# A change to a kernel

A Trainium2 kernel in Tile. Each change is traced through the code before it is run; then its result is given, and at the end why.

## The inputs

From the reference program:

~~~python
D_MODEL = 1024
BATCH = 1
SEQ = 1024
DEPTH = 1
GRID_W = 64
WIN_H_MAX = 8
WIN_W = 16
ATTN_HEADS = 8
ATTN_HEAD_DIM = 64
ATTN_WIDTH = ATTN_HEADS * ATTN_HEAD_DIM
DN_HEADS = 4
DN_HEAD_DIM = 128
DN_WIDTH = DN_HEADS * DN_HEAD_DIM
DN_CONV = 5
DN_CHUNK = 64
D_MIX = ATTN_WIDTH + DN_WIDTH
IN_COLS = 3 * ATTN_WIDTH + 4 * DN_WIDTH + 4 * DN_HEADS
N_GROUPS = 8
EXPERTS_PER_GROUP = 8
N_EXPERTS = N_GROUPS * EXPERTS_PER_GROUP
TOP_K_IN_GROUP = 2
D_EXPERT = D_MODEL // 4
MOE_BLOCK = 256
EPS = 1e-6
kernel_name = 'hybrid_na_gdn_hmoe_block'
_drawn_inputs = setup_inputs
def setup_inputs(seed: int = 0) -> dict:
    key = jax.random.key(seed)
    ks = jax.random.split(key, 24)
    f32 = jnp.float32
    nrm = lambda k, shape, s: jax.random.normal(k, shape, f32) * s
    gain = lambda k, shape: 1.0 + 0.01 * jax.random.normal(k, shape, f32)
    L = DEPTH
    dt = jnp.exp(jax.random.uniform(ks[9], (L, 2, DN_HEADS), f32, np.log(1e-3), np.log(1e-1)))
    return {
        'x': nrm(ks[0], (BATCH, SEQ, D_MODEL), 1.0),
        'ln1_g': gain(ks[1], (L, D_MODEL)),
        'w_in': nrm(ks[2], (L, D_MODEL, IN_COLS), D_MODEL ** -0.5),
        'attn_q_norm_g': gain(ks[3], (L, ATTN_HEAD_DIM)),
        'attn_k_norm_g': gain(ks[4], (L, ATTN_HEAD_DIM)),
        'attn_rpb': nrm(ks[5], (L, ATTN_HEADS, 2 * WIN_H_MAX - 1, 2 * WIN_W - 1), 0.1),
        'attn_out_norm_g': gain(ks[6], (L, ATTN_WIDTH)),
        'dn_conv_w': nrm(ks[7], (L, DN_CONV, 3 * DN_WIDTH), DN_CONV ** -0.5),
        'dn_a_log': jnp.log(jax.random.uniform(ks[8], (L, 2, DN_HEADS), f32, 1.0, 16.0)),
        'dn_dt_bias': dt + jnp.log(-jnp.expm1(-dt)),
        'dn_out_norm_g': gain(ks[10], (L, DN_HEAD_DIM)),
        'w_out': nrm(ks[11], (L, D_MIX, D_MODEL), D_MIX ** -0.5),
        'ln2_g': gain(ks[12], (L, D_MODEL)),
        'router_group_w': nrm(ks[13], (L, D_MODEL, N_GROUPS), D_MODEL ** -0.5),
        'router_group_b': nrm(ks[14], (L, N_GROUPS), 0.01),
        'router_expert_w': nrm(ks[15], (L, D_MODEL, N_EXPERTS), D_MODEL ** -0.5),
        'router_expert_b': nrm(ks[16], (L, N_EXPERTS), 0.01),
        'expert_w_gate': nrm(ks[17], (L, N_EXPERTS, D_MODEL, D_EXPERT), D_MODEL ** -0.5),
        'expert_w_up': nrm(ks[18], (L, N_EXPERTS, D_MODEL, D_EXPERT), D_MODEL ** -0.5),
        'expert_w_down': nrm(ks[19], (L, N_EXPERTS, D_EXPERT, D_MODEL), D_EXPERT ** -0.5),
    }
def setup_inputs(seed=0):
    import zlib
    import numpy as np
    out = dict(_drawn_inputs(seed))
    spreads = {}
    factors = {'ln1_g': 3.419,
     'attn_q_norm_g': 5.32,
     'attn_k_norm_g': 5.974,
     'attn_out_norm_g': 5.575,
     'dn_out_norm_g': 6.419,
     'ln2_g': 4.292,
     'router_group_b': 5.399,
     'router_expert_b': 6.69}
    for name, (base, spread) in spreads.items():
        noise = np.random.default_rng([zlib.crc32(name.encode()), seed]).standard_normal(out[name].shape)
        drawn = base * np.exp(spread * noise) if base else spread * noise
        out[name] = __import__('jax').numpy.asarray(drawn.astype(out[name].dtype))
    for name, factor in factors.items():
        out[name] = (out[name] * factor).astype(out[name].dtype)
    return out
~~~

## The kernel

This version passes the check below. Parts that the changes do not touch are left out, as marked.

~~~python
from contextlib import ExitStack
import concourse.bass as bass
import concourse.tile as tile
from concourse import mybir
from concourse.masks import make_identity
from concourse._compat import with_exitstack
F32 = mybir.dt.float32
F32R = mybir.dt.float32r
I32 = mybir.dt.int32
U32 = mybir.dt.uint32
AF = mybir.ActivationFunctionType
OP = mybir.AluOpType
BF16 = mybir.dt.bfloat16
AX = mybir.AxisListType
PSUM = bass.MemoryType.PSUM
DRAM = bass.MemoryType.DRAM
P = 128
S = 1024
D = 1024
NT = S // P
NK = D // P
AH, AD = 8, 64
DH, DD = 4, 128
CH = 64
NCH = S // CH
EPS = 1e-6
NEG = -1.0e30
CAP = 64
OOB = 65536.0
MW = 12
KC0 = (0, 8, 24, 32)
@with_exitstack
def tile_layer(ctx, tc, a, out, dbg=None):
    nc = tc.nc
    pe, act, dve, pool, sp = nc.tensor, nc.scalar, nc.vector, nc.gpsimd, nc.sync
    def dump(name, t):
        if dbg and name in dbg:
            sp.dma_start(dbg[name], t)
    cst = ctx.enter_context(tc.tile_pool(name="cst", bufs=1))
    dram = ctx.enter_context(tc.tile_pool(name="scr", bufs=1, space=DRAM))
    ident = cst.tile([P, P], F32, name="ident")
    make_identity(nc, ident)
    mhalf = cst.tile([P, 32], F32, name="mhalf")
    pool.memset(mhalf, -0.5)
    def rsqrt(dst, src):
        n = src.shape[1]
        pool.tensor_tensor(dst, src, mhalf[:, :n], op=OP.pow)
    mix = ExitStack()
    psF = mix.enter_context(tc.tile_pool(name="psF", bufs=3, space=PSUM))
    prj = ExitStack()
    hpool = prj.enter_context(tc.tile_pool(name="hpool", bufs=1))
    h_hi = hpool.tile([P, NK, S], F32R, name="h_hi")
    h_lo = hpool.tile([P, NK, S], F32R, name="h_lo")
    lng = ExitStack()
    dnp = lng.enter_context(tc.tile_pool(name="dnp", bufs=1, side="right"))
    qkT = dnp.tile([P, 2, DH, S], F32, name="qkT")
    wpl = prj.enter_context(tc.tile_pool(name="wpl", bufs=2))
    psP = ExitStack()
    psB = psP.enter_context(tc.tile_pool(name="psB", bufs=5, space=PSUM, side="right"))
    def load_split(src, cols):
        hi = wpl.tile([P, NK, 256], F32R, name="w_hi")[:, :, :cols]
        lo = wpl.tile([P, NK, 256], F32R, name="w_lo")[:, :, :cols]
        for k in range(0, NK, 2):
            raw = wpl.tile([P, 2, 256], F32, name="w_raw")[:, :, :cols]
            sp.dma_start(raw, src[:, k:k + 2])
            act.activation(hi[:, k:k + 2], raw, AF.Copy)
            dve.tensor_sub(lo[:, k:k + 2], raw, hi[:, k:k + 2].bitcast(F32))
        return hi, lo
    def mm3(dst, st, mv):
        n = len(st)
        for i in range(n):
            (sh, sl), (mh, ml) = st[i], mv[i]
            pe.matmul(dst, sh, mh, start=(i == 0), stop=False)
            pe.matmul(dst, sh, ml, start=False, stop=False)
            pe.matmul(dst, sl, mh, start=False, stop=(i == n - 1))
    e0 = ExitStack()
    xp = e0.enter_context(tc.tile_pool(name="xp", bufs=8, side="right"))
    xs = e0.enter_context(tc.tile_pool(name="xs", bufs=2, side="right"))
    ln1 = cst.tile([P, NK], F32, name="ln1")
    ss = cst.tile([P, 3, NT], F32, name="ss")
    hn = []
    for t in range(NT):
        xt = xp.tile([P, D], F32, name="xt")
        (sp if t % 2 == 0 else act).dma_start(xt, a["x"][t * P:(t + 1) * P, :])
        if t == 3:
            act.dma_start(ln1, a["ln1"])
        hn.append(xt)
    for t in range(NT):
        xt = hn[t]
        sq = xs.tile([P, D], F32, name="sq")
# ... lines 91 to 97 left out
        if t % 4 == 3:
            t0 = t - 3
            for k in range(NK):
                pt = psB.tile([P, 4, P], F32, name="pB")
# ... lines 102 to 106 left out
                dve.scalar_tensor_tensor(h_lo[:, k, t0 * P:(t0 + 4) * P], pf, ln1[:, k:k + 1], hi.bitcast(F32),
                                         op0=OP.mult, op1=OP.subtract)
    e0.close()
    onesm = cst.tile([P, P], F32, name="onesm")
    pool.memset(onesm, 1.0)
    blk = dnp.tile([P, 2, 64], F32, name="blk")
# ... lines 113 to 115 left out
    sel = dnp.tile([P, 2, P], F32, name="sel")
# ... lines 117 to 119 left out
    tri = dnp.tile([P, 2, 64], F32, name="tri")
# ... lines 121 to 125 left out
    i64 = dnp.tile([P, 64], F32, name="i64")
    dve.tensor_copy(i64[0:64, :], ident[0:64, 0:64])
    dve.tensor_copy(i64[64:128, :], ident[64:128, 64:128])
    ag = dnp.tile([P, 2, DH], F32, name="ag")
# ... lines 130 to 132 left out
    convw = dnp.tile([P, 12, 5], F32, name="convw")
    act.dma_start(convw, a["convw"])
    qkg = cst.tile([P, 2], F32, name="qkg")
# ... lines 136 to 138 left out
    cv = dnw.enter_context(tc.tile_pool(name="cv", bufs=2))
    nat = dnw.enter_context(tc.tile_pool(name="nat", bufs=2))
    dabT = cv.tile([64, S], F32, name="acc")
    whi, wlo = load_split(a["w_dab"], 64)
    for n in range(2):
        pd = psF.tile([P, 512], F32, name="pA")
# ... lines 145 to 148 left out
    gt = dnp.tile([P, 10, NCH, DH], F32, name="gt")
    X, T1, T2, BETA, G, GC, EGC, DL, C1, C2 = (gt[:, i] for i in range(10))
    egl = dnp.tile([P, 2, NCH, DH], F32, name="egl")
    nE = dnp.tile([P, NCH, DH], F32, name="nE")
    def gates():
        pg = psB.tile([P, 512], F32, name="pB")
# ... lines 155 to 181 left out
        pc = psB.tile([P, 512], F32, name="pB")
# ... lines 183 to 193 left out
    k_d = dram.tile([S, DH, DD], F32, name="k_d")
    v_d = dram.tile([S, DH, DD], F32, name="v_d")
    SA_d = dram.tile([P, NCH, DH, 2, CH], F32, name="SA_d")
    kq = cst.tile([P, 4, NT, DH], F32, name="kq")
    cq = cst.tile([P, 3, NT, DH], F32, name="cq")
    KSS, QSS, NK1, RK = (kq[:, i] for i in range(4))
    def dn_mm(m, wsp):
        whi, wlo = (v[:, :, (m % 2) * P:(m % 2) * P + P] for v in wsp)
        raw = cv.tile([P, S + 4], F32, name="raw")
        pool.memset(raw[:, 0:2], 0.0)
        pool.memset(raw[:, S + 2:S + 4], 0.0)
        for n in range(2):
            pd = psF.tile([P, 512], F32, name="pA")
            mm3(pd, [(whi[:, k, :], wlo[:, k, :]) for k in range(NK)],
                [(h_hi[:, k, n * 512:(n + 1) * 512], h_lo[:, k, n * 512:(n + 1) * 512]) for k in range(NK)])
            act.activation(raw[:, 2 + n * 512:2 + (n + 1) * 512], pd, AF.Copy)
        return raw
    def dn_conv(m, raw):
        sec, h = divmod(m, 4)
        acc = cv.tile([P, S], F32, name="acc")
        act.activation(acc, raw[:, 0:S], AF.Copy, scale=convw[:, m, 0:1])
        for t in range(1, 5):
            dve.scalar_tensor_tensor(acc, raw[:, t:t + S], convw[:, m, t:t + 1], acc, op0=OP.mult, op1=OP.add)
        dst = qkT[:, sec, h, :] if sec < 2 else acc
        act.activation(dst, acc, AF.Silu)
        return dst
    def dn_turn(m, dst):
        sec, h = divmod(m, 4)
        for t in range(0, NT, 4):
            pt = psB.tile([P, 4, P], F32, name="pB")
            for j in range(4):
                pe.transpose(pt[:, j, :], dst[:, (t + j) * P:(t + j + 1) * P], ident)
            if sec < 2:
                sq = nat.tile([P, 4, P], F32, name="sq")
                act.activation(sq, pt, AF.Square)
                dve.tensor_reduce((KSS, QSS)[sec][:, t:t + 4, h], sq, axis=AX.X, op=OP.add)
            if sec != 1:
                nt = nat.tile([P, 4, P], F32, name="nt")
# ... lines 232 to 237 left out
    dcp = dec.enter_context(tc.tile_pool(name="dcp", bufs=1, side="right"))
    dc2 = dec.enter_context(tc.tile_pool(name="dc2", bufs=2, side="right"))
    de = dcp.tile([P, NCH, DH, CH], F32, name="de")
    def decay(n):
        dg = dc2.tile([P, 8, CH], F32, name="dg")
        gcb = GC[:, n:n + 2, :].rearrange("p n h -> p (n h)")[:, :, None].to_broadcast([P, 8, CH])
        pool.tensor_tensor(dg, i64[:, None, :].to_broadcast([P, 8, CH]), gcb, op=OP.mult)
        pr = psB.tile([P, 8, CH], F32, name="pB")
# ... lines 246 to 254 left out
    def norms():
# ... lines 256 to 259 left out
        prk = psB.tile([P, 512], F32, name="pB")
# ... lines 261 to 268 left out
    def chunk_mats(n):
        dve.tensor_tensor(de[:, n:n + 2], de[:, n:n + 2], C1[:, n:n + 2, :, None].to_broadcast([P, 2, DH, CH]), op=OP.mult)
        cm = dc2.tile([P, 2, DH, 2, CH], F32, name="cm")
        for j in range(2):
            pG = psB.tile([P, DH, 2, CH], F32, name="pB")
            for hh in range(DH):
                for d in range(2):
                    c0 = step(d, n + j) * CH
                    pe.matmul(pG[d * 64:(d + 1) * 64, hh], qkT[:, 0, hh, c0:c0 + CH], qkT[:, :, hh, c0:c0 + CH],
                              start=True, stop=True)
            dve.tensor_tensor(cm[:, j], pG, de[:, n + j, :, None, :].to_broadcast([P, DH, 2, CH]), op=OP.mult)
        pool.dma_start(SA_d[:, n:n + 2], cm)
# ... lines 281 to 303 left out
    dn_turn(11, last)
    dec.close()
    dnw.close()
    npool = prj.enter_context(tc.tile_pool(name="npool", bufs=2, reuse_waits="tile"))
    z_d = dram.tile([S, DH * DD], F32, name="z_d")
    av_d = dram.tile([S, AH * AD], F32, name="av_d")
    q_d = dram.tile([2, P, 2, 2, 2, S // 2], F32, name="q_d")
    kk_d = dram.tile([2, P, 2, 2, S], F32, name="kk_d")
    border = (2, 3, 0, 1, 6, 4, 7, 5)
    def nat_mm(tp, wsp):
        pd = psF.tile([P, 2, 256], F32, name="pA")
        for j in range(2):
            tk = slice((2 * tp + j) * P, (2 * tp + j + 1) * P)
            mm3(pd[:, j], [(h_hi[:, k, tk], h_lo[:, k, tk]) for k in range(NK)],
                [(wsp[0][:, k, :], wsp[1][:, k, :]) for k in range(NK)])
        return pd
    def nat_out(b, tp, pd):
        kind, half = divmod(b, 2)
        ev = npool.tile([P, 2, 256], F32, name="ev")
        act.activation(ev, pd, AF.Copy)
        dst = (z_d, av_d)[kind][tp * 256:(tp + 1) * 256, half * 256:(half + 1) * 256]
        act.dma_start(dst.rearrange("(j p) c -> p j c", p=P), ev)
    def nat_norm(pd):
        pv = pd.rearrange("p j (h e) -> p (j h) e", e=AD)
        qn = npool.tile([P, 8, AD], F32, name="qn")
        rs = npool.tile([P, 3, 8], F32, name="rsn")
        act.activation(qn, pv, AF.Square)
        dve.tensor_reduce(rs[:, 0], qn, axis=AX.X, op=OP.add)
        dve.tensor_scalar(rs[:, 1], rs[:, 0], 1.0 / AD, EPS, op0=OP.mult, op1=OP.add)
        rsqrt(rs[:, 2], rs[:, 1])
        dve.tensor_tensor(qn, pv, rs[:, 2, :, None].to_broadcast([P, 8, AD]), op=OP.mult)
        return qn
    def nat_turn(b, tp, qn):
        kind, half = divmod(b, 2)
        pt = psF.tile([P, 2, 2, P], F32, name="pA")
        for j in range(2):
            for c in range(2):
                dst = pt[:, c, j]
                if kind == 2:
                    dst = pt[:, c].rearrange("p j t -> p (j t)").rearrange("p (w r x) -> p r w x", w=4, r=4)[:, 2 * j:2 * j + 2]
                pe.transpose(dst, qn[:, j * 4 + c * 2:j * 4 + c * 2 + 2].rearrange("p h e -> p (h e)"), ident)
        gain = qkg[:, kind - 2:kind - 1]
        pf = pt.rearrange("p c j t -> p c (j t)")
        ev = npool.tile([P, 2, 2, 256], F32, name="ev2")
        act.activation(ev[:, 0].bitcast(F32R), pf, AF.Copy, scale=gain)
        dve.scalar_tensor_tensor(ev[:, 1], pf, gain, ev[:, 0], op0=OP.mult, op1=OP.subtract)
        if kind == 3:
            pool.dma_start(kk_d[half].rearrange("p i c t -> p (i c) t")[:, :, tp * 256:(tp + 1) * 256],
                           ev.rearrange("p i c t -> p (i c) t"))
        else:
            dst = q_d[half, :, tp // 2].rearrange("p i c (w y) -> p (i c w) y", w=4)
            pool.dma_start(dst[:, :, tp % 2 * 64:tp % 2 * 64 + 64], ev.rearrange("p i c (w y) -> p (i c w) y", w=4))
    ws = {b: load_split(a["w_nat"][b], 256) for b in border[:2]}
    scn = ExitStack()
    X_d = dram.tile([2, P, 2, 32, 32], F32, name="X_d")
    T_d = dram.tile([P, NCH, DH, CH], F32, name="T_d")
    NH = NCH * DH
    Sv = SA_d.rearrange("(d b r) n h s (e c) -> s d b e (n h) r c", d=2, b=2, e=2)[0]
    inv = ExitStack()
    cbp = inv.enter_context(tc.tile_pool(name="cbp", bufs=1, side="right"))
    cb = cbp.tile([P, NH, 32], F32, name="cb")
    pool.dma_start(cb[0:32], Sv[0, 0, 1].rearrange("m r c -> r m c"))
    pool.dma_start(cb[96:128], Sv[1, 1, 0].rearrange("m r c -> r m c"))
    with tc.tile_pool(name="sy", bufs=1, side="right") as sy:
        sa = sy.tile([P, 2, 32, 32], F32, name="sa")
        sf = sy.tile([P, 2, 32, 32], F32, name="sf")
        xt = sy.tile([P, 2, 32, 32], F32, name="xt")
        tmp = sy.tile([P, 512], F32, name="tmp")
# ... lines 372 to 387 left out
    with tc.tile_pool(name="ty", bufs=1, side="right") as ty:
        TT = ty.tile([P, NH, CH], F32, name="TT")
        XdT = ty.tile([P, NH, 32], F32, name="XdT")
        wt = ty.tile([P, NH, 32], F32, name="wt")
        pool.memset(TT[32:64, :, 0:32], 0.0)
        pool.memset(TT[64:96, :, 32:64], 0.0)
        for m0, m1 in ((0, 16), (16, 64)):
            for d in range(2):
                for b in range(2):
                    p0 = d * 64 + b * 32
                    pool.dma_start(TT[p0:p0 + 32, m0:m1, b * 32:b * 32 + 32],
                                   X_d[d, d * 64 + m0:d * 64 + m1, b].rearrange("m p q -> p m q"))
                    sp.dma_start(XdT[p0:p0 + 32, m0:m1], X_d[1 - d, d * 64 + m0:d * 64 + m1, b].rearrange("m p q -> p m q"))
        for g in range(4):
            ms = range(g * 16, g * 16 + 16)
            gs = slice(g * 16, g * 16 + 16)
            pw = psB.tile([P, 16, 32], F32, name="pB")
            for m in ms:
                pe.matmul(pw[32:64, m % 16], cb[0:32, m], XdT[0:32, m], start=True, stop=True)
                pe.matmul(pw[64:96, m % 16], cb[96:128, m], XdT[96:128, m], start=True, stop=True)
            act.activation(wt[32:64, gs], pw[32:64], AF.Copy)
            dve.tensor_copy(wt[64:96, gs], pw[64:96])
            px = psB.tile([P, 16, 32], F32, name="pB")
            for m in ms:
                pe.matmul(px[0:32, m % 16], wt[32:64, m], TT[32:64, m, 32:64], start=True, stop=True)
                pe.matmul(px[96:128, m % 16], wt[64:96, m], TT[64:96, m, 0:32], start=True, stop=True)
            act.activation(TT[0:32, gs, 32:64], px[0:32], AF.Copy, scale=-1.0)
            dve.tensor_scalar(TT[96:128, gs, 0:32], px[96:128], -1.0, None, op0=OP.mult)
            pool.dma_start(T_d[:, g * 4:g * 4 + 4], TT[:, gs].rearrange("p (n h) c -> p n h c", h=DH))
    inv.close()
    psP.close()
    on_d = dram.tile([2, S, DH * DD], F32, name="on_d")
    sc1 = scn.enter_context(tc.tile_pool(name="sc1", bufs=1, side="right"))
    sc2 = scn.enter_context(tc.tile_pool(name="sc2", bufs=2, side="right"))
    psK = scn.enter_context(tc.tile_pool(name="psK", bufs=1, space=PSUM, side="right"))
    hf = [slice(d * 64, d * 64 + 64) for d in range(2)]
    atb = [sc1.tile([P, 2, DH, 2, CH], F32, name=f"at{i}") for i in range(2)]
    wb = [sc1.tile([P, DH, 2, DD], F32, name=f"w{i}") for i in range(2)]
# ... lines 426 to 429 left out
    for n in range(NCH):
        ch = [slice(step(d, n) * CH, step(d, n) * CH + CH) for d in range(2)]
        kn = sc2.tile([P, DH, DD], F32, name="kn")
        vn = sc2.tile([P, DH, DD], F32, name="vn")
        at, w = atb[n % 2], wb[n % 2]
# ... lines 435 to 440 left out
        kd = sc2.tile([P, DH, DD], F32, name="kd")
# ... lines 442 to 444 left out
        else:
            r = sc2.tile([P, DH, DD], F32, name="r")
            pk = psK.tile([P, DH, DD], F32, name="pk")
# ... lines 448 to 451 left out
        pw = psK.tile([P, DH, DD], F32, name="pw")
# ... lines 453 to 457 left out
        if n < NCH - 1:
            sn = sc2.tile([P, DH, 2, DD], F32, name="sn")
            for g in range(0, DH, 2):
                ps = psK.tile([P, 2, 2, DD], F32, name=f"ps{g}")
# ... lines 462 to 464 left out
                    dve.tensor_copy(sn[:, g:g + 2], ps)
                else:
                    pool.tensor_tensor(sn[:, g:g + 2], st[:, g:g + 2],
                                       egl[:, :, n, g:g + 2].rearrange("p d h -> p h d")[:, :, :, None].to_broadcast([P, 2, 2, DD]),
                                       op=OP.mult)
                    dve.tensor_tensor(sn[:, g:g + 2], ps, sn[:, g:g + 2], op=OP.add)
        o = sc2.tile([P, DH, DD], F32, name="o")
        if n > 0:
            po = psK.tile([P, DH, DD], F32, name="po")
            for h in range(DH):
                for d in range(2):
                    pe.matmul(po[hf[d], h], qkT[:, 1, h, ch[d]], st[:, h, d], start=True, stop=True)
                act.activation(o[:, h], po[:, h], AF.Copy, scale=EGC[:, n, h:h + 1])
        po = psK.tile([P, DH, DD], F32, name="po")
        for h in range(DH):
            for d in range(2):
                pe.matmul(po[hf[d], h], at[hf[d], 0, h, d], w[hf[d], h, d], start=True, stop=True)
        if n == 0:
            dve.tensor_copy(o, po)
        else:
            dve.tensor_tensor(o, po, o, op=OP.add)
        for d in range(2):
            pool.dma_start(on_d[d, ch[d]], o[hf[d]].rearrange("p h e -> p (h e)"))
        if n < NCH - 1:
            st = sn
    todo = []
    for bi, b in enumerate(border):
        if bi + 1 < len(border) and border[bi + 1] not in ws:
            ws[border[bi + 1]] = load_split(a["w_nat"][border[bi + 1]], 256)
        for tp in range(NT // 2):
            pd = nat_mm(tp, ws[b])
            if todo:
                nat_turn(*todo.pop())
            if b // 2 < 2:
                nat_out(b, tp, pd)
            else:
                todo.append((b, tp, nat_norm(pd)))
    nat_turn(*todo.pop())
    scn.close()
    lng.close()
    prj.close()
    atp = mix.enter_context(tc.tile_pool(name="atp", bufs=1, reuse_waits="tile"))
    e4 = ExitStack()
    a1 = e4.enter_context(tc.tile_pool(name="a1", bufs=1, side="right", reuse_waits="tile"))
    a2 = e4.enter_context(tc.tile_pool(name="a2", bufs=2, side="right", reuse_waits="tile"))
    psQ = mix.enter_context(tc.tile_pool(name="psQ", bufs=2, space=PSUM, side="right", reuse_waits="tile"))
    aTs = [p.tile([P, AH // 2, S // 2], F32, name="aT") for p in (a1, atp)]
    vw = a1.tile([P, 4, 4, AH * AD], F32, name="vw")
    for w in range(4):
        for r in range(4):
            src = av_d.rearrange("(g r c) f -> r c g f", g=4, r=4)[r, KC0[w]:KC0[w] + 32]
            sp.dma_start(vw[r * 32:(r + 1) * 32, w], src)
    blocks = [(half, pr, w, h) for half in range(2) for pr in range(AH // 2) for w in range(4) for h in range(2)]
    qks, lgs, bts, pvs, pTs = {}, {}, {}, {}, {}
    def load_qk(half, pr):
        q2 = a2.tile([P, 2, 512], F32R, name="q2")
        k2 = a2.tile([P, 2, 768], F32R, name="k2")
        kl = a2.tile([64, 2, 768], F32R, name="kl")
        heads = lambda v: v.rearrange("(h e) t -> e h t", h=2)
        ks = slice(half * 256, half * 256 + 768)
        for u in range(2):
            pool.dma_start(q2[u * 64:(u + 1) * 64], heads(q_d[pr // 2, :, half, u, pr % 2]))
            pool.dma_start(k2[u * 64:(u + 1) * 64], heads(kk_d[pr // 2, :, 0, pr % 2, ks]))
        pool.dma_start(kl, heads(kk_d[pr // 2, :, 1, pr % 2, ks]))
        qks[half, pr] = q2, k2, kl
    def attn_logits(i):
        half, pr, w, h = blocks[i]
        if w == 0 and h == 0:
            if i == 0:
                load_qk(0, 0)
            if i + 8 < len(blocks):
                load_qk(*blocks[i + 8][:2])
        if h == 0:
            bts[i // 2] = a2.tile([P, 2, 384], F32, name="bt")
            sp.dma_start(bts[i // 2], a["bias"][pr, w * 2 + half])
        q2, k2, kl = qks[half, pr]
        kv = lambda t: t.rearrange("p (r c) -> p r c", c=64)[:, :, KC0[w]:KC0[w] + 32]
        pq = psQ.tile([P, 384], F32, name="pq")
        pqv = pq.rearrange("p (r c) -> p r c", c=32)
        pe.matmul(pqv, q2[:, h, w * P:(w + 1) * P], kv(k2[:, h]), start=True, stop=False)
        pe.matmul(pqv, q2[0:64, h, w * P:(w + 1) * P], kv(kl[:, h]), start=False, stop=True)
        mx = a2.tile([P, 4], F32, name="mx", bufs=4)
        lg = lgs[i] = a2.tile([P, 384], F32, name="lg", bufs=4)
        dve.tensor_tensor_reduce(lg, pq, bts[i // 2][:, h], 1.0, NEG, op0=OP.add, op1=OP.max, accum_out=mx[:, 0:1])
        dve.tensor_scalar(mx[:, 1:2], mx[:, 0:1], -1.0, None, op0=OP.mult)
        act.activation(lg, lg, AF.Exp, bias=mx[:, 1:2], accum_out=mx[:, 2:3])
        dve.reciprocal(mx[:, 3:4], mx[:, 2:3])
        dve.tensor_scalar(lg, lg, mx[:, 3:4], None, op0=OP.mult)
    def attn_turn(i):
        lg = lgs.pop(i)
        pt = psQ.tile([P, 4, P], F32, name="pt")
        for g in range(3):
            pe.transpose(pt[:, g], lg[:, g * P:(g + 1) * P], ident)
        pTs[i] = a2.tile([P, 3, P], F32, name="pT")
        act.activation(pTs[i], pt[:, 0:3], AF.Copy)
    def attn_values(i):
        half, pr, w, h = blocks[i]
        if h == 0:
            pvs[i // 2] = psQ.tile([P, P], F32, name="pv", bufs=1)
        pv, pT, hc = pvs[i // 2], pTs.pop(i), (pr * 2 + h) * AD
        for g in range(3):
            pe.matmul(pv[h * 64:h * 64 + 64], vw[:, w, half + g, hc:hc + AD], pT[:, g], start=(g == 0), stop=(g == 2))
        if h == 1:
            av = aTs[half][:, pr].rearrange("p (r c) -> p r c", c=64)[:, :, w * 16:w * 16 + 16]
            return dve.tensor_copy(av, pv.rearrange("p (r c) -> p r c", c=16))
    rc = mix.enter_context(tc.tile_pool(name="rc", bufs=1, reuse_waits="tile"))
    o2 = mix.enter_context(tc.tile_pool(name="o2", bufs=2, reuse_waits="tile"))
    wop = mix.enter_context(tc.tile_pool(name="wop", bufs=1, reuse_waits="tile"))
    dng = rc.tile([P, 1], F32, name="dng")
    sp.dma_start(dng, a["dng"])
    aog = rc.tile([P, AH // 2], F32, name="aog")
    sp.dma_start(aog, a["aog"])
    def load_wo(half):
        hi = wop.tile([P, 4, D], F32R, name="wo_hi")
        lo = wop.tile([P, 4, D], F32R, name="wo_lo")
        for k in range(4):
            for n in range(0, D, 512):
                raw = wop.tile([P, 512], F32, name="wo_raw", bufs=2)
                sp.dma_start(raw, a["w_out"][:, half * 4 + k, n:n + 512])
                act.activation(hi[:, k, n:n + 512], raw, AF.Copy)
                dve.tensor_sub(lo[:, k, n:n + 512], raw, hi[:, k, n:n + 512].bitcast(F32))
        return hi, lo
    xd_d = dram.tile([S, D], F32, name="xd_d")
    dns = {}
    def dn_pre(t):
        tk = slice(t * P, (t + 1) * P)
        zt = o2.tile([P, DH, DD], F32, name="zt")
        sp.dma_start(zt.rearrange("p h e -> p (h e)"), z_d[tk])
        ot = o2.tile([P, DH, DD], F32, name="ot")
        ob = o2.tile([P, DH, DD], F32, name="ob")
        sp.dma_start(ot.rearrange("p h e -> p (h e)"), on_d[0, tk])
        sp.dma_start(ob.rearrange("p h e -> p (h e)"), on_d[1, tk])
        x2 = o2.tile([P, D], F32, name="x2", bufs=5)
        sp.dma_start(x2, a["x"][tk, :])
        act.activation(zt, zt, AF.Silu)
        dve.tensor_tensor(ot, ot, ob, op=OP.add)
        act.activation(ob, ot, AF.Square)
        ms = o2.tile([P, 3, DH], F32, name="ms")
        dve.tensor_reduce(ms[:, 0], ob, axis=AX.X, op=OP.add)
        dve.scalar_tensor_tensor(ms[:, 1], ms[:, 0], 1.0 / DD, cq[:, 2, t], op0=OP.mult, op1=OP.mult)
        dve.tensor_scalar(ms[:, 1], ms[:, 1], EPS, None, op0=OP.add)
        rsqrt(ms[:, 2], ms[:, 1])
        dve.tensor_tensor(ms[:, 2], ms[:, 2], cq[:, 1, t], op=OP.mult)
        for h in range(DH):
            dve.scalar_tensor_tensor(ot[:, h], ot[:, h], ms[:, 2, h:h + 1], zt[:, h], op0=OP.mult, op1=OP.mult)
        dns[t] = ot, x2
    def dn_turn2(t):
        ot, x2 = dns[t]
        pt = psF.tile([P, DH, P], F32, name="pA")
        for h in range(DH):
            pe.transpose(pt[:, h], ot[:, h], ident)
        d_hi = o2.tile([P, DH, P], F32R, name="t_hi")
        d_lo = o2.tile([P, DH, P], F32R, name="t_lo")
        act.activation(d_hi, pt, AF.Copy, scale=dng)
        dve.scalar_tensor_tensor(d_lo, pt, dng, d_hi.bitcast(F32), op0=OP.mult, op1=OP.subtract)
        dns[t] = d_hi, d_lo, x2
    def dn_mm2(t):
        d_hi, d_lo, x2 = dns.pop(t)
        for n in range(2):
            pw = psF.tile([P, 512], F32, name="pA")
            cs = slice(n * 512, (n + 1) * 512)
            mm3(pw, [(d_hi[:, k], d_lo[:, k]) for k in range(4)], [(wo[0][:, k, cs], wo[1][:, k, cs]) for k in range(4)])
            dve.tensor_tensor(x2[:, cs], pw, x2[:, cs], op=OP.add)
        pool.dma_start(xd_d[t * P:(t + 1) * P], x2)
    tbl = dram.tile([64 * S, 4], I32, name="tbl")
    tblv = tbl.rearrange("(b p r) w -> b p r w", p=P, r=32)
    ln2 = rc.tile([P, 2, NK], F32, name="ln2")
    wr = rc.tile([P, NK, 72], F32, name="wr")
    br = rc.tile([P, 72], F32, name="br")
    iot = rc.tile([P, 64], F32, name="iot")
    tokc = rc.tile([P, NT], F32, name="tokc")
    before = rc.tile([P, P], BF16, name="before")
    onesb = rc.tile([P, P], BF16, name="onesb")
    oh = rc.tile([P, NT, 64], BF16, name="oh")
    x2_d = dram.tile([S, D], F32, name="x2_d")
    fa = rc.tile([P, 2, NT], F32, name="fa")
    def router_consts():
        pad = rc.tile([P, 32, 4], I32, name="pad")
# ... lines 643 to 653 left out
        pool.affine_select(before, onesb, pattern=[[1, P]], compare_op=OP.is_gt, fill=0.0, base=0, channel_multiplier=-1)
    aos, rts, placed = {}, {}, []
    def ao_pre(t):
        aT = aTs[t // 4][:, :, t % 4 * P:t % 4 * P + P]
        x2 = o2.tile([P, D], F32, name="x2", bufs=5)
        sp.dma_start(x2, xd_d[t * P:(t + 1) * P])
        sq = o2.tile([P, AH // 2, P], F32, name="zt")
        act.activation(sq, aT, AF.Square)
        a_hi = o2.tile([P, AH // 2, P], F32R, name="t_hi")
        a_lo = o2.tile([P, AH // 2, P], F32R, name="t_lo")
        dve.tensor_tensor(aT, aT, aog[:, :, None].to_broadcast([P, AH // 2, P]), op=OP.mult)
        act.activation(a_hi, aT, AF.Copy)
        dve.tensor_sub(a_lo, aT, a_hi.bitcast(F32))
        aos[t] = x2, sq, a_hi, a_lo
    def ao_mm(t):
        x2, sq, a_hi, a_lo = aos[t]
        tk = slice(t * P, (t + 1) * P)
        psa = psQ.tile([P, 384], F32, name="pq")
        for pr in range(AH // 2):
            pe.matmul(psa[:, 0:1], sq[:, pr], onesm[:, 0:1], start=(pr == 0), stop=(pr == 3))
        dve.tensor_scalar(fa[:, 0, t:t + 1], psa[:, 0:1], 1.0 / (AH * AD), EPS, op0=OP.mult, op1=OP.add)
        rsqrt(fa[:, 1, t:t + 1], fa[:, 0, t:t + 1])
        for n in range(2):
            pw = psF.tile([P, 512], F32, name="pA")
# ... lines 678 to 683 left out
    def router_turn(t):
        x2 = aos.pop(t)[0]
        rt = o2.tile([P, 64], F32, name="rt")
        xT = o2.tile([P, NK, P], F32, name="xTr")
        act.activation(xT.rearrange("p k t -> p (k t)"), x2, AF.Square, accum_out=rt[:, 0:1])
        dve.tensor_scalar(rt[:, 1:2], rt[:, 0:1], 1.0 / D, EPS, op0=OP.mult, op1=OP.add)
        rsqrt(rt[:, 2:3], rt[:, 1:2])
        for g in range(2):
            pt = psQ.tile([P, 4, P], F32, name="pt")
            for k in range(4):
                pe.transpose(pt[:, k], x2[:, (g * 4 + k) * P:(g * 4 + k + 1) * P], ident)
            if g == 0:
                act.activation(xT[:, g * 4:g * 4 + 4], pt, AF.Copy)
            else:
                dve.tensor_copy(xT[:, g * 4:g * 4 + 4], pt)
        rts[t] = rt, xT
    def router_pick(t):
        rt, xT = rts[t]
        pl = psQ.tile([P, 384], F32, name="pq")
        for k in range(NK):
            pe.matmul(pl[:, :72], xT[:, k], wr[:, k], start=(k == 0), stop=(k == NK - 1))
        lg = o2.tile([P, 72], F32, name="rlg")
        dve.scalar_tensor_tensor(lg, pl[:, :72], rt[:, 2:3], br, op0=OP.mult, op1=OP.add)
        mi = o2.tile([P, 2, 8], U32, name="mi")
        mf = o2.tile([P, 2, 8], F32, name="mf")
# ... lines 709 to 715 left out
        ig = o2.tile([P, 8, 8], F32, name="ig")
# ... lines 717 to 721 left out
        gk = o2.tile([P, 3, 2], F32, name="gk")
        GATE, EID, RNK = (gk[:, i] for i in range(3))
        dve.scalar_tensor_tensor(EID, gs.to_broadcast([P, 2]), 8.0, mf[:, 1, 0:2], op0=OP.mult, op1=OP.add)
        o64 = o2.tile([P, 2, 64], F32, name="o64")
# ... lines 726 to 729 left out
        dve.scalar_tensor_tensor(rt[:, 6:7], rt[:, 5:6], 1.0, rt[:, 4:5], op0=OP.add, op1=OP.mult)
        dve.reciprocal(GATE[:, 0:1], rt[:, 6:7])
        dve.tensor_tensor(GATE[:, 1:2], GATE[:, 0:1], rt[:, 5:6], op=OP.mult)
        row = o2.tile([P, 2, 4], I32, name="row", bufs=NT)
        rf = row.bitcast(F32)
        dve.tensor_copy(row[:, :, 0:2], tokc[:, t:t + 1, None].to_broadcast([P, 2, 2]))
        dve.tensor_copy(rf[:, :, 2], GATE)
        dve.tensor_copy(rf[:, :, 3], rt[:, 2:3].to_broadcast([P, 2]))
        rts[t] = o64, EID, RNK, row
    def router_rank(t):
        o64, EID, RNK, row = rts.pop(t)
        pn = psQ.tile([P, P], F32, name="pv", bufs=1)
        for u in range(t):
            pe.matmul(pn[:, :64], onesb, oh[:, u], start=(u == 0), stop=False)
        pe.matmul(pn[:, :64], before, oh[:, t], start=(t == 0), stop=True)
        for c in range(2):
            dve.scalar_tensor_tensor(o64[:, c], o64[:, c], 1.0, pn[:, :64], op0=OP.mult, op1=OP.mult, accum_out=RNK[:, c:c + 1])
        slot = o2.tile([P, 2], I32, name="slot", bufs=NT)
        dve.scalar_tensor_tensor(slot, EID, float(S), RNK, op0=OP.mult, op1=OP.add)
        for c in range(2):
            ins = pool.indirect_dma_start(out=tbl, out_offset=bass.IndirectOffsetOnAxis(ap=slot[:, c:c + 1], axis=0),
                                          in_=row[:, c], in_offset=None)
            for i in placed:
                tc.declare_no_dep(ins.ins, i.ins, reason="every token and expert has its own slot")
            placed.append(ins)
    stages = ((ao_pre, 1), (ao_mm, 0), (router_turn, -1), (router_pick, -2), (router_rank, -3))
    tail = [(f, i + o) for i in range(-1, NT + 3) for f, o in stages if 0 <= i + o < NT]
    wo = load_wo(1)
    dn_pre(0)
    nb = len(blocks)
    for i in range(nb + 3):
        if i < nb:
            attn_logits(i)
        if 0 <= i - 2 < nb:
            attn_turn(i - 2)
        if 0 <= i - 3 < nb:
            last = attn_values(i - 3)
        t, q = divmod(i - 1, 4)
        if q == 0 and 0 <= t < NT - 1:
            dn_pre(t + 1)
        if q == 1 and 0 <= t < NT:
            dn_turn2(t)
        if q == 3 and 0 <= t < NT:
            dn_mm2(t)
        if i == 33:
            router_consts()
            wo = load_wo(0)
        if i > 38 and i % 2 == 0 and not (tail[0][0] is ao_pre and tail[0][1] == 4):
            f, t = tail.pop(0)
            f(t)
    e4.close()
    mwA = ctx.enter_context(tc.tile_pool(name="mwA", bufs=4, side="right", reuse_waits="tile"))
    def load_w(mw, e, eng=sp, after=None, how=mybir.DependencyClass.Sync, w=None, parts=(0, 1, 2)):
        if w is None:
            w = mw.tile([P, 3, 2048], F32, name="we")
        for i in parts:
            ins = eng.dma_start(w[:, i], a[("w_gate", "w_up", "w_down")[i]][e].rearrange("(p k) f -> p (k f)", p=P))
            if after is not None:
                tc.add_manual_dep(ins.ins, after.ins.name, mybir.DependencyInfo(how, mybir.DependencyReason.DATA),
                                  reason="more urgent transfers first")
        return w
    steps = [(gp, gp * 8 + j) for j in range(8) for gp in range(4)]
    wt = {}
    pace = [steps[i // 2][1] + 32 * (i % 2) for i in range(4)]
    for f, t in [(None, 0)] + tail:
        ins = f(t) if f else last
        if f is None or f is ao_mm and 4 <= t < 7:
            e = pace.pop(0)
            wt.setdefault(e % 32, []).append(load_w(mwA, e, after=ins))
    cnt = rc.tile([1, 64], F32, name="cnt")
    lim = rc.tile([1, 14], F32, name="lim")
    over = o2.tile([P, D], F32, name="x2", bufs=5)[0:1, :64 * 14].rearrange("p (e i) -> p e i", i=14)
    ci = cst.tile([1, 128], I32, name="ci")
    pn = psQ.tile([P, P], F32, name="pv", bufs=1)
    for u in range(NT):
        pe.matmul(pn[0:1, :64], onesb[:, 0:1], oh[:, u], start=(u == 0), stop=(u == NT - 1))
    dve.tensor_copy(cnt, pn[0:1, :64])
    dve.tensor_tensor(ci[:, 0:32], cnt[:, 0:32], cnt[:, 32:64], op=OP.max)
    pool.iota(lim, pattern=[[CAP, 14]], base=2 * CAP, channel_multiplier=0, allow_small_or_imprecise_dtypes=True)
    dve.tensor_tensor(over, cnt[:, :, None].to_broadcast([1, 64, 14]), lim[:, None, :].to_broadcast([1, 64, 14]), op=OP.is_gt)
    dve.tensor_reduce(cnt, over, axis=AX.X, op=OP.add)
    dve.tensor_copy(ci[:, 64:128], cnt)
    dve.tensor_reduce(lim[:, 0:1], cnt, axis=AX.X, op=OP.add)
    dve.tensor_copy(ci[:, 32:33], lim[:, 0:1])
    mix.close()
    m1 = ctx.enter_context(tc.tile_pool(name="m1", bufs=1, reuse_waits="tile"))
    m2 = ctx.enter_context(tc.tile_pool(name="m2", bufs=2, reuse_waits="tile"))
    mwB = ctx.enter_context(tc.tile_pool(name="mwB", bufs=2, reuse_waits="tile"))
    psX = ctx.enter_context(tc.tile_pool(name="psX", bufs=2, space=PSUM, reuse_waits="tile"))
    ln2p = m1.tile([P, NK], F32, name="ln2p")
    act.dma_start(ln2p, a["ln2"][:, 1])
    tS = [m1.tile([P, 32, 4], I32, name=f"tS{i}") for i in range(2)]
    tv = tbl.rearrange("(d e r) w -> d r e w", d=2, r=S)
    for tl in range(2):
        for d in range(2):
            (act, sp)[d].dma_start(tS[tl][d * 64:(d + 1) * 64], tv[d, tl * CAP:(tl + 1) * CAP])
    LA = 3
    xgb = [m1.tile([P, D], F32, name=f"xg{i}") for i in range(LA + 1)]
    xg2 = [m1.tile([P, D], F32, name=f"xh{i}") for i in range(2)]
    for x in xgb + xg2:
        dve.memset(x, 0.0)
    rows = {gp: [] for gp in range(4)}
    def gather(xg, meta, n):
        return pool.indirect_dma_start(out=xg[:n], out_offset=None, in_=x2_d, in_offset=bass.IndirectOffsetOnAxis(ap=meta[:n, 0:1], axis=0),
                                bounds_check=S - 1, oob_is_err=False)
    def turn(xg, n):
        xT = m2.tile([P, NK, P], F32, name="xT", bufs=3)
        for g in range(2):
            pt = psX.tile([P, 4, P], F32, name="pt")
            for k in range(4):
                pe.transpose(pt[:, k, :n], xg[:n, g * 4 + k:D:NK], ident[:n, :n])
            dve.tensor_tensor(xT[:, g * 4:g * 4 + 4, :n], pt[:, :, :n],
                              ln2p[:, g * 4:g * 4 + 4, None].to_broadcast([P, 4, n]), op=OP.mult)
        return xT
    def experts(ws, meta, xT, gp, between=None):
        n = CAP * len(ws)
        mf = meta.bitcast(F32)
        pp = psX.tile([P, 2, 256], F32, name="pp")
        order = [(k, d) for k in range(NK) for d in range(len(ws))]
        if between is None:
            order.sort(key=lambda kd: kd[1])
        for k, d in order:
            pe.matmul(pp[d * CAP:(d + 1) * CAP], xT[:, k, d * CAP:(d + 1) * CAP],
                      ws[d][:, 0:2, k * 256:(k + 1) * 256], start=(k == 0), stop=(k == NK - 1))
        if between:
            between()
        sg = m2.tile([P, 256], F32, name="sg")
        act.activation(sg[:n], pp[:n, 0], AF.Silu, scale=mf[:n, 3:4])
        dve.scalar_tensor_tensor(sg[:n], pp[:n, 1], mf[:n, 3:4], sg[:n], op0=OP.mult, op1=OP.mult)
        ph = psX.tile([P, 2, P], F32, name="ph", bufs=1)
        for k in range(2):
            pe.transpose(ph[:, k, :n], sg[:n, k:256:2], ident[:n, :n])
        hT = m2.tile([P, 2, P], F32, name="hT")
        act.activation(hT[:, :, :n], ph[:, :, :n], AF.Copy)
        yg = m2.tile([P, D], F32, name="yg", bufs=3)
        for c in range(2):
            cs = slice(c * 512, (c + 1) * 512)
            po = psX.tile([P, 512], F32, name="po")
            for k in range(2):
                for d, w in enumerate(ws):
                    pe.matmul(po[d * CAP:(d + 1) * CAP], hT[:, k, d * CAP:(d + 1) * CAP],
                              w[:, 2, k * D + c * 512:k * D + (c + 1) * 512], start=(k == 0), stop=(k == 1))
            dve.tensor_scalar(yg[:n, cs], po[:n], mf[:n, 2:3], None, op0=OP.mult)
        ins = pool.indirect_dma_start(out=out, out_offset=bass.IndirectOffsetOnAxis(ap=meta[:n, 0:1], axis=0), in_=yg[:n],
                                      in_offset=None, bounds_check=S - 1, oob_is_err=False, compute_op=OP.add)
        if gp is None:
            return
        for g, ii in rows.items():
            if g != gp:
                for i in ii:
                    tc.declare_no_dep(ins.ins, i.ins, reason="rows of the tokens of other groups")
        rows[gp].append(ins)
    NS = len(steps)
    more, xTs = {}, {}
    def second(i):
        e = steps[i][1]
        more[i] = nc.values_load(ci[:, e:e + 1], min_val=0, max_val=S)
        with tc.If(more[i] > CAP):
            gather(xg2[i % 2], tS[1][:, e], P)
    for i in range(LA):
        ins = gather(xgb[i], tS[0][:, steps[i][1]], P)
    xTs[0] = turn(xgb[0], P)
    second(0)
    for i in range(NS):
        gp, e = steps[i]
        if i + 2 < NS:
            f = steps[i + 2][1]
            mw = mwB if i % 3 == 0 else mwA
            args = (pool, ins, mybir.DependencyClass.NoSync) if i == 0 else ()
            if i + 2 < NS - 1:
                wt[f] = (load_w(mw, f, *args), load_w(mw, f + 32, *args))
            else:
                wt[f] = [load_w(mw, f + 32 * d, parts=(0, 1)) for d in range(2)]
                for d in range(2):
                    load_w(mw, f + 32 * d, w=wt[f][d], parts=(2,))
        if i + LA < NS:
            gather(xgb[(i + LA) % (LA + 1)], tS[0][:, steps[i + LA][1]], P)
        def ahead():
            if i + 1 < NS:
                xTs[i + 1] = turn(xgb[(i + 1) % (LA + 1)], P)
        experts(wt[e], tS[0][:, e], xTs[i], gp, ahead if i + 1 < NS else None)
        if i + 1 < NS:
            second(i + 1)
        with tc.If(more[i] > CAP):
            experts(wt[e], tS[1][:, e], turn(xg2[i % 2], P), gp, list)
    rest = nc.values_load(ci[:, 32:33], min_val=0, max_val=S)
    with tc.If(rest > 0):
        with tc.For_i(0, 64) as e:
            left = nc.values_load(ci[:, bass.ds(e + 64, 1)], min_val=0, max_val=14)
            with tc.For_i(0, left) as i:
                w = load_w(mwA, e)
                meta = m2.tile([P, 4], I32, name="meta")
                sp.dma_start(meta[:CAP], tbl[bass.ds(e * S + i * CAP + 2 * CAP, CAP)])
                gather(xg2[0], meta, CAP)
                experts([w], meta, turn(xg2[0], CAP), None)
def layout(inputs):
    import numpy as np
    g = {k: np.asarray(v) for k, v in inputs.items()}
    a = {}
    col = lambda v, n: np.ascontiguousarray(v.reshape(n, P).T)
    a["x"] = g["x"][0]
    a["ln1"] = col(g["ln1_g"][0], NK)
    w = g["w_in"][0]
    wk = lambda cols: w[:, cols].reshape(NK, P, -1).transpose(1, 0, 2)
    dq = 3 * AH * AD
    order = [dq + s * 512 + h * P for s in (1, 0, 2) for h in range(4)]
    a["w_dn"] = np.stack([np.concatenate([wk(slice(c, c + P)) for c in order[i:i + 2]], 2) for i in range(0, 12, 2)])
    cw = g["dn_conv_w"][0]
    a["convw"] = np.ascontiguousarray(np.stack([cw[:, c - dq:c - dq + P].T for c in order], 1))
    dab0 = 3584
    wd = np.zeros((P, NK, 64), np.float32)
    for d in range(2):
        for ab in range(2):
            wd[:, :, d * 32 + ab * 4:d * 32 + ab * 4 + 4] = wk(slice(dab0 + ab * 8 + d * 4, dab0 + ab * 8 + d * 4 + 4))
    a["w_dab"] = wd
    a["w_nat"] = np.stack([wk(slice(c, c + 256)) for c in (3072, 3328, 1024, 1280, 0, 256, 512, 768)])
    a["qkg"] = np.stack([np.tile(g[k][0], 2) for k in ("attn_q_norm_g", "attn_k_norm_g")], 1)
    a["aog"] = col(g["attn_out_norm_g"][0], 4)
    a["dng"] = g["dn_out_norm_g"][0][:, None]
    l2 = g["ln2_g"][0]
    a["ln2"] = np.stack([col(l2, NK), l2.reshape(P, NK)], 1)
    a["w_r"] = np.concatenate([g["router_group_w"][0], g["router_expert_w"][0]], 1).reshape(NK, P, 72).transpose(1, 0, 2)
    a["b_r"] = np.concatenate([g["router_group_b"][0], g["router_expert_b"][0]])[None]
    a["w_gate"], a["w_up"], a["w_down"] = (g[f"expert_w_{n}"][0] for n in ("gate", "up", "down"))
    a["w_out"] = g["w_out"][0].reshape(NK, P, D).transpose(1, 0, 2)
    rpb = g["attn_rpb"][0]
    bias = np.full((AH // 2, 8, P, 2, 384), NEG, np.float32)
    qr, qc = np.divmod(np.arange(P), 16)
    kr, kc = np.divmod(np.arange(384), 32)
    for w in range(4):
        for half in range(2):
            r, c = (half * 8 + qr)[:, None], (w * 16 + qc)[:, None]
            rr, cc = (half * 4 + kr)[None], (KC0[w] + kc)[None]
            r0, c0 = np.clip(r - 4, 0, 8), np.clip(c - 8, 0, 48)
            ok = (rr >= r0) & (rr < r0 + 8) & (cc >= c0) & (cc < c0 + 16)
            qi, ki = np.nonzero(ok)
            for h in range(AH):
                bias[h // 2, w * 2 + half, qi, h % 2, ki] = rpb[h, (rr - r + 7)[qi, ki], (cc - c + 15)[qi, ki]]
    a["bias"] = bias
    a["a_log"], a["dt_bias"] = g["dn_a_log"][0], g["dn_dt_bias"][0]
    return {k: np.ascontiguousarray(v) for k, v in a.items()}
def kernel(**inputs):
    import concourse.bacc as bacc
    from concourse.bass_utils import run_bass_kernel_spmd
    arrays = layout(inputs)
    nc = bacc.Bacc("TRN2", target_bir_lowering=False, num_devices=1)
    args = {k: nc.dram_tensor(f"in_{k}", v.shape, mybir.dt.from_np(v.dtype), kind="ExternalInput").ap()
            for k, v in arrays.items()}
    out = nc.dram_tensor("out", (S, D), F32, kind="ExternalOutput").ap()
    with tile.TileContext(nc) as tc:
        tile_layer(tc, args, out)
    r = run_bass_kernel_spmd(nc, [{f"in_{k}": v for k, v in arrays.items()}], core_ids=[0])
    return r.results[0]["out"].reshape(1, S, D)
~~~

## The check

Each version is built for the chip and then run in the instruction-level simulator with its race detector on. The run must end, and the outputs must be finite and agree with the reference within bounds. A version can fail by a data race, a semaphore race, a deadlock, NaN or inf, wrong values, a read of memory that it has not written, or a refusal by the build. The simulator fills memory that was never written with NaN and refuses most reads of bytes that still belong to an earlier tile. Tile gives a tile its slot at its first write; tiles of one tag take their slots in the order in which the code first writes them, while other ready work may be reordered; a deadlock over slots is found when the kernel is built.

## Change 1, to the kernel above

~~~diff
--- before.py
+++ after.py
@@ -493,22 +493,19 @@
             ws[border[bi + 1]] = load_split(a["w_nat"][border[bi + 1]], 256)
         for tp in range(NT // 2):
             pd = nat_mm(tp, ws[b])
-            if todo:
-                nat_turn(*todo.pop())
             if b // 2 < 2:
                 nat_out(b, tp, pd)
             else:
                 todo.append((b, tp, nat_norm(pd)))
-    nat_turn(*todo.pop())
+            if len(todo) > 1:
+                nat_turn(*todo.pop(0))
     scn.close()
     lng.close()
-    prj.close()
-    atp = mix.enter_context(tc.tile_pool(name="atp", bufs=1, reuse_waits="tile"))
     e4 = ExitStack()
     a1 = e4.enter_context(tc.tile_pool(name="a1", bufs=1, side="right", reuse_waits="tile"))
     a2 = e4.enter_context(tc.tile_pool(name="a2", bufs=2, side="right", reuse_waits="tile"))
     psQ = mix.enter_context(tc.tile_pool(name="psQ", bufs=2, space=PSUM, side="right", reuse_waits="tile"))
-    aTs = [p.tile([P, AH // 2, S // 2], F32, name="aT") for p in (a1, atp)]
+    aTs = [a1.tile([P, AH // 2, S // 2], F32, name="aT")]
     vw = a1.tile([P, 4, 4, AH * AD], F32, name="vw")
     for w in range(4):
         for r in range(4):
@@ -567,6 +564,12 @@
         if h == 1:
             av = aTs[half][:, pr].rearrange("p (r c) -> p r c", c=64)[:, :, w * 16:w * 16 + 16]
             return dve.tensor_copy(av, pv.rearrange("p (r c) -> p r c", c=16))
+    for i in range(3):
+        attn_logits(i)
+    nat_turn(*todo.pop())
+    prj.close()
+    atp = mix.enter_context(tc.tile_pool(name="atp", bufs=1, reuse_waits="tile"))
+    aTs.append(atp.tile([P, AH // 2, S // 2], F32, name="aT"))
     rc = mix.enter_context(tc.tile_pool(name="rc", bufs=1, reuse_waits="tile"))
     o2 = mix.enter_context(tc.tile_pool(name="o2", bufs=2, reuse_waits="tile"))
     wop = mix.enter_context(tc.tile_pool(name="wop", bufs=1, reuse_waits="tile"))
@@ -758,7 +761,7 @@
     dn_pre(0)
     nb = len(blocks)
     for i in range(nb + 3):
-        if i < nb:
+        if 3 <= i < nb:
             attn_logits(i)
         if 0 <= i - 2 < nb:
             attn_turn(i - 2)
@@ -823,17 +826,16 @@
     for tl in range(2):
         for d in range(2):
             (act, sp)[d].dma_start(tS[tl][d * 64:(d + 1) * 64], tv[d, tl * CAP:(tl + 1) * CAP])
-    LA = 3
+    LA = 2
     xgb = [m1.tile([P, D], F32, name=f"xg{i}") for i in range(LA + 1)]
-    xg2 = [m1.tile([P, D], F32, name=f"xh{i}") for i in range(2)]
-    for x in xgb + xg2:
+    for x in xgb:
         dve.memset(x, 0.0)
     rows = {gp: [] for gp in range(4)}
     def gather(xg, meta, n):
         return pool.indirect_dma_start(out=xg[:n], out_offset=None, in_=x2_d, in_offset=bass.IndirectOffsetOnAxis(ap=meta[:n, 0:1], axis=0),
                                 bounds_check=S - 1, oob_is_err=False)
     def turn(xg, n):
-        xT = m2.tile([P, NK, P], F32, name="xT", bufs=3)
+        xT = m2.tile([P, NK, P], F32, name="xT")
         for g in range(2):
             pt = psX.tile([P, 4, P], F32, name="pt")
             for k in range(4):
@@ -885,7 +887,7 @@
         e = steps[i][1]
         more[i] = nc.values_load(ci[:, e:e + 1], min_val=0, max_val=S)
         with tc.If(more[i] > CAP):
-            gather(xg2[i % 2], tS[1][:, e], P)
+            gather(xgb[i % (LA + 1)], tS[1][:, e], P)
     for i in range(LA):
         ins = gather(xgb[i], tS[0][:, steps[i][1]], P)
     xTs[0] = turn(xgb[0], P)
@@ -911,7 +913,7 @@
         if i + 1 < NS:
             second(i + 1)
         with tc.If(more[i] > CAP):
-            experts(wt[e], tS[1][:, e], turn(xg2[i % 2], P), gp, list)
+            experts(wt[e], tS[1][:, e], turn(xgb[i % (LA + 1)], P), gp, list)
     rest = nc.values_load(ci[:, 32:33], min_val=0, max_val=S)
     with tc.If(rest > 0):
         with tc.For_i(0, 64) as e:
@@ -920,8 +922,8 @@
                 w = load_w(mwA, e)
                 meta = m2.tile([P, 4], I32, name="meta")
                 sp.dma_start(meta[:CAP], tbl[bass.ds(e * S + i * CAP + 2 * CAP, CAP)])
-                gather(xg2[0], meta, CAP)
-                experts([w], meta, turn(xg2[0], CAP), None)
+                gather(xgb[0], meta, CAP)
+                experts([w], meta, turn(xgb[0], CAP), None)
 def layout(inputs):
     import numpy as np
     g = {k: np.asarray(v) for k, v in inputs.items()}
~~~

### Trace

1. The diff, hunk by hunk.
 - Projection loop: `nat_turn` moves behind `nat_norm`, as `if len(todo) > 1: nat_turn(*todo.pop(0))`. Touches tags `qn`, `ev2`, `pA`.
 - After the loop: the last `nat_turn`, `prj.close()` and the `atp` pool move later. `aTs` starts with the `a1` tile only.
 - After `attn_values`: `attn_logits(0..2)`, then the last `nat_turn`, `prj.close()`, `atp`, `aTs.append`.
 - Attention loop: `if 3 <= i < nb`.
 - Experts: `LA` 3 to 2, `xg2` dropped, `xT` from 3 buffers to 2. Overflow gathers and turns use `xgb[i % 3]`, and the tail loop uses `xgb[0]`.

2. Does the delayed turn lose or repeat a tile? `border` has kinds 1, 1, 0, 0, 3, 2, 3, 2, so `todo` first fills at b=6.
 - At b=6, tp=0 the length is 1 and nothing is turned.
 - At tp=1 the length is 2 and tp=0 is turned. At b=4, tp=0 the turn is (6, 3).
 - At b=5, tp=3 the turn is (5, 2), leaving only (5, 3).
 The 16 appended entries give 15 turns in the loop and one after it, so every entry is turned once.

3. Can `qn` with `bufs=2` stall? `nat_norm(j)` fills one slot while entry j-1 holds the other. `nat_turn(j-1)` follows at once, and `nat_norm(j+1)` takes the slot of j-1. That release depends only on transposes whose inputs are ready. For `pA` with 3 slots, `pd` of j is read by the Square and the multiply of `nat_norm(j)`, and `pt` of j-1 by its two evacuations. Neither release waits for a later `pA` tile, so no cycle forms.

4. Do the three early logits read DRAM that the postponed turn has yet to write? `load_qk(0, 0)` and `load_qk(*blocks[8][:2])`, that is (0, 1), run at i=0.
 - Both have `pr // 2 == 0`, so they read `q_d[0, :, 0]` and `kk_d[0]`.
 - `q_d[0]` comes from b=4, last turned at b=7, tp=0. `kk_d[0]` comes from b=6, last turned at b=4, tp=0.
 - The postponed (5, 3) writes `q_d[1, :, 1]`.
 - (0, 2) is first loaded at i=8, after the postponed turn in the code.
 The bytes exist before every read, and Tile's tracking of the DRAM tiles supplies the waits.

5. Slots for the early logits.
 - `lg` and `mx` have 4 buffers: blocks 0 to 2 take three, block 3 takes the fourth. Block 4 reuses the first, whose `attn_turn(0)` ran at i=2.
 - `bt` has 2: pairs 0 and 1. Pair 2 comes at i=4, after blocks 0 and 1 read pair 0.
 - `q2`, `k2`, `kl` hold (0, 0) and (0, 1). (0, 2) arrives at i=8, after block 7.
 - `pq` has 2, each freed by its `tensor_tensor_reduce`.
 The main loop skips logits for i=0 to 2, so none is computed twice. `attn_turn(0)` at i=2 finds `lgs[0]`.

6. Does SBUF hold `prj` together with `a1` and `a2`? Both are open now, so the sum is in bytes per partition.
 - Left: `hpool` 65536. `wpl` is 2 x (8192 + 8192 + 2048) = 36864. `npool` is 2 x (2048 + 2048 + 128 + 4096) = 16640. `cst`: ident 512, mhalf 128, ln1 128, ss 128, onesm 512, qkg 128, kq 512, cq 384, ci 512 = 2944, small tiles, here and in the other pools, counted generously at 128. Left total 121984.
 - Right: `a1` is 8192 + 32768 = 40960. `a2` is q2 8192, k2 12288, kl 12288, bt 6144, lg 6144, mx 512, pT 3072 = 48640. Right total 89600.
 Sum 211584. The Trainium skill's SBUF page gives 224 KiB less 16 KiB of descriptor scratch, about 208 KiB. It fits with about 1,200 bytes over. `atp` opens only after `prj.close()`, so it does not join this sum. An unprinted extra `cst` tile could eat the margin, but none is visible.

7. PSUM in that interval: `psF` has 3 banks; `psQ` has pq 2, pt 2, pv 1. That is 8 banks of 8, with `psK` closed by `scn.close()`. The postponed `nat_turn` uses `psF`, which stays open in `mix`.

8. Are pools closed in a legal order? On the left, `prj` sits on `cst`, and nothing is opened above it there before it closes. `e4` and its pools are on the right, emptied by `scn.close()` and `lng.close()`. Then `atp`, `rc`, `o2`, `wop` go onto the freed left side. `aTs[1]` is needed by `attn_values` only for half 1, blocks from 32 on, long after the append.

9. Queue cycles around the move. On TensorE the postponed transposes stand behind the logits, whose waits are loads of finished DRAM and slots freed by the scan. On the pool queue the last `q_d` store stands behind `load_qk`, which does not need it. `wo` and `dn_pre` tiles wait for `prj` tiles, all released by work earlier in the code. No logit waits for those. The chain closes.

10. Sharing `xgb` with the overflow, by hand.
 - Start: steps 0 and 1 into xgb0 and xgb1, `turn(xgb[0])`, then `second(0)` may refill xgb0.
 - i=0: step 2 into xgb2; `ahead` turns xgb1; `second(1)` may refill xgb1; the `If` turns xgb0.
 - i=1: step 3 into xgb0, whose overflow turn is already coded; `ahead` turns xgb2; `second(2)` refills xgb2; the `If` turns xgb1.
 - i=15: step 17 into xgb2, last read by the overflow of 14; `ahead` turns xgb1 for 16; the `If` turns xgb0.
 - i=31: no gather, no `ahead`; the `If` turns xgb1, refilled by `second(31)` at i=30 after step 31 was turned.
 Every refill follows the turn of the previous contents, and Tile adds the write-after-read waits.

11. Stale rows: could a skipped out-of-bounds row be NaN? All three `xgb` are memset to 0.0, so a skipped row keeps zeros or an earlier token's finite row. Tokens stay in their own columns of `xT` and rows of `yg`, and the scatter skips the same index through `bounds_check=S - 1`. Such rows reach no output. The tail loop's `xgb[0]` is initialised too.

12. `xT` with two slots: after `ahead` of trip i, `xTs[i+1]` is live; the overflow turn of i takes the other, since `xTs[i]` was read by matmuls coded before `between()`. In trip i+1 the next `ahead` comes after the matmuls reading `xTs[i+1]`, with the overflow tile also used up. At most two are live, so neither rotation nor a free list deadlocks.

13. `ins` for the step-0 `load_w` is now the gather of step 1, on the same pool queue and earlier in the code. Weight tags, counts and the `i % 3` choice of pool are unaltered, and the expert region shrinks.

14. Weighing: the riskiest new item is the overlap of `prj` with `a1` and `a2`, closed by the sum of 211584 against about 212,800. The riskiest new access is the overflow gather into `xgb[i % (LA + 1)]`, closed by `ahead` turning that buffer before `second(i + 1)`. No fault was found, so a pass is expected, the remaining risk being space.

Verdict before the run: it passes the check (chance of passing: 80 in 100).

### Result

The version passed the check.

## Why change 1 passed

A near version deadlocked:

~~~text
DeadlockException: Deadlock detected!
Tile we_8627 (needed by I-8628, InstDMACopy from kernel.py::789) is waiting for a slot of tag 'we' (without tag= or offset=, a tile's tag is its name) of pool 'mwA' (bufs=4); all of that tag's slots are held by we_7661, we_7825, we_7944, we_8064.
Tile xg2_8447 (needed by I-8451, InstMemset from kernel.py::833) is waiting for a slot of tag 'xg2' (without tag= or offset=, a tile's tag is its name) of pool 'm1' (bufs=1); all of that tag's slots are held by xg2_8446.
[cut]
~~~

From that version to this one:

~~~diff
--- before.py
+++ after.py
@@ -829,6 +829,5 @@
     LA = 2
     xgb = [m1.tile([P, D], F32, name=f"xg{i}") for i in range(LA + 1)]
-    xg2 = m1.tile([P, D], F32, name="xg2")
-    for x in xgb + [xg2]:
+    for x in xgb:
         dve.memset(x, 0.0)
     rows = {gp: [] for gp in range(4)}
@@ -865,5 +864,5 @@
         hT = m2.tile([P, 2, P], F32, name="hT")
         act.activation(hT[:, :, :n], ph[:, :, :n], AF.Copy)
-        yg = m2.tile([P, D], F32, name="yg")
+        yg = m2.tile([P, D], F32, name="yg", bufs=3)
         for c in range(2):
             cs = slice(c * 512, (c + 1) * 512)
@@ -889,5 +888,5 @@
         more[i] = nc.values_load(ci[:, e:e + 1], min_val=0, max_val=S)
         with tc.If(more[i] > CAP):
-            gather(xg2, tS[1][:, e], P)
+            gather(xgb[i % (LA + 1)], tS[1][:, e], P)
     for i in range(LA):
         ins = gather(xgb[i], tS[0][:, steps[i][1]], P)
@@ -912,8 +911,8 @@
                 xTs[i + 1] = turn(xgb[(i + 1) % (LA + 1)], P)
         experts(wt[e], tS[0][:, e], xTs[i], gp, ahead if i + 1 < NS else None)
-        with tc.If(more[i] > CAP):
-            experts(wt[e], tS[1][:, e], turn(xg2, P), gp, list)
         if i + 1 < NS:
             second(i + 1)
+        with tc.If(more[i] > CAP):
+            experts(wt[e], tS[1][:, e], turn(xgb[i % (LA + 1)], P), gp, list)
     rest = nc.values_load(ci[:, 32:33], min_val=0, max_val=S)
     with tc.If(rest > 0):
@@ -924,6 +923,6 @@
                 meta = m2.tile([P, 4], I32, name="meta")
                 sp.dma_start(meta[:CAP], tbl[bass.ds(e * S + i * CAP + 2 * CAP, CAP)])
-                gather(xg2, meta, CAP)
-                experts([w], meta, turn(xg2, CAP), None)
+                gather(xgb[0], meta, CAP)
+                experts([w], meta, turn(xgb[0], CAP), None)
 def layout(inputs):
     import numpy as np
~~~

The easiest place to break was the naming of the row buffers. With `LA = 2`, `name=f"xg{i}") for i in range(LA + 1)` makes tags `xg0`, `xg1` and `xg2`. A tile's tag is its name, as the message states, and pool `m1` has `bufs=1`. The near version adds `xg2 = m1.tile([P, D], F32, name="xg2")`: a second tile on the tag of `xgb[2]`.

Its message fits: `xg2_8447`, needed by I-8451, an `InstMemset`, waits for a slot held by `xg2_8446`. The memsets run `xgb` first and the only other tile of that name is `xgb[2]`, so the holder is `xgb[2]`, still needed by gathers and turns throughout the expert loop. The overflow `turn(xg2, P)` of step 0 needs the new tile, and the code first writes its `pt` tiles before those of the turn of `xgb[2]` in trip 1; tiles of one tag take their slots in that order, so the turns that read `xgb[2]`, and with them its release, cannot come first. The `we_8627` line is likely a consequence: the experts that would free weights cannot proceed.

This version creates no extra tile, so each `m1` tag has one tile. Overflow rows reuse `xgb[i % (LA + 1)]`, safe because `ahead` turns the next buffer before `second(i + 1)` refills it. The original kernel used `name=f"xh{i}"`, which cannot meet `xg0` to `xg3`. The deciding rule comes from the message and Tile's tag rule. The build found that deadlock, so no program reached a chip.

The trace in hindsight. The forecast was right. Step 10 carries the verdict on the shared buffers, and recounting trips 0, 1, 15 and 31 agrees with it. Step 6 also recounts to 211584 of about 212,800 bytes, small tiles at 128, about 1,200 over; the pass settles its doubt about an unprinted `cst` tile for this build. Step 12's rotation of two `xT` slots holds. What no step examined is tag names: `xgb[2]` bears the name `xg2`, formerly the variable of the overflow buffers, and only the absence of a second tile so named keeps `m1` free of the near version's deadlock. Step 11 leans on left-out lines for the padding rows of `tbl`.

To carry over. When a change alters a count that feeds formatted tile names, or adds a tile to a pool with `bufs=1`, list every resulting name: two long-lived tiles of one name in one pool, without `tag=` or `offset=`, share a tag and can deadlock over its slot.
